# A change to a kernel

A Trainium2 kernel in raw Bass. Each change is traced through the code before it is run; then its result is given, and at the end why.

## The inputs

From the reference program:

~~~python
D_MODEL = 1024
BATCH = 1
SEQ = 256
DEPTH = 2
CHUNK = 64
Q_BLOCK = 128
LN_EPS = 1e-5
SB_HEADS = 8
SB_HEAD_DIM = 64
SB_WIDTH = SB_HEADS * SB_HEAD_DIM
RET_HEADS = 4
RET_HEAD_DIM = 128
RET_WIDTH = RET_HEADS * RET_HEAD_DIM
EVEN_IN = 3 * SB_WIDTH + 4 * RET_WIDTH
EVEN_MIX = SB_WIDTH + RET_WIDTH
DIFF_HEADS = 8
DIFF_HEAD_DIM = 64
DIFF_V_DIM = 2 * DIFF_HEAD_DIM
DIFF_QK = DIFF_HEADS * 2 * DIFF_HEAD_DIM
DIFF_VW = DIFF_HEADS * DIFF_V_DIM
ODD_IN = 2 * DIFF_QK + DIFF_VW
N_GROUPS = 4
EXPERTS_PER_GROUP = 8
N_EXPERTS = N_GROUPS * EXPERTS_PER_GROUP
TOP_K = 2
EXPERT_FF = 512
MOE_BLOCK = 128
N_EVEN = (DEPTH + 1) // 2
N_ODD = DEPTH // 2
GRID_W = 64
CTX_LEN = 256
N_MIXERS = 4
EPS = 1e-6
ROPE_THETA = 10000.0
NEG_INF = -1e30
HEAD_DIM = 64
D_FF = -(-(8 * D_MODEL) // (3 * 256)) * 256
SWA_HEADS = D_MODEL // HEAD_DIM
SWA_KV_HEADS = 4
SWA_WINDOW = 128
NA_HEADS = D_MODEL // HEAD_DIM
NA_KH = 8
NA_KW = 16
NA_QCB = 16
NA_SLAB = 2 * NA_KW
MLA_HEADS = 16
MLA_NOPE = 64
def setup_inputs(seed=0):
    out = dict(first_inputs(seed))
    for name, value in second_inputs(seed + 1).items():
        if name != "x":
            out[name + "_2"] = value
    return out
def setup_inputs(seed=0):
    import zlib
    import numpy as np
    out = dict(_drawn_inputs(seed))
    spreads = {}
    factors = {'b_ada': 2.813,
     'ret_gn_g': 8.0,
     'lambda_q1': 3.441,
     'lambda_k1': 5.108,
     'lambda_q2': 3.379,
     'lambda_k2': 4.735,
     'diff_subln_g': 8.0,
     'moe_b_group': 8.0,
     'moe_b_router': 5.877,
     'b_ada_2': 4.385,
     'g_mix_2': 8.0,
     'g_ffn_2': 2.67,
     'swa_g_q_2': 8.0,
     'swa_g_k_2': 8.0,
     'swa_sink_2': 8.0,
     'na_g_q_2': 8.0,
     'na_g_k_2': 8.0,
     'na_rpb_2': 8.0}
    for name, (base, spread) in spreads.items():
        noise = np.random.default_rng([zlib.crc32(name.encode()), seed]).standard_normal(out[name].shape)
        drawn = base * np.exp(spread * noise) if base else spread * noise
        out[name] = __import__('jax').numpy.asarray(drawn.astype(out[name].dtype))
    for name, factor in factors.items():
        out[name] = (out[name] * factor).astype(out[name].dtype)
    return out
~~~

## The kernel

This version passes the check below. Parts that the changes do not touch are left out, as marked.

~~~python
from contextlib import ExitStack
import numpy as np
import concourse.bass as bass
from concourse import mybir
F32 = mybir.dt.float32
I32 = mybir.dt.int32
ALU = mybir.AluOpType
ACT = mybir.ActivationFunctionType
AX_X = mybir.AxisListType.X
P = 128
D = 1024
KT = D // P
S = 256
DEPTH = 2
ALPHA = (2.0 * DEPTH) ** 0.25
EPS_LN, EPS_RMS = 1e-5, 1e-6
SB_HEADS, RET_HEADS, DIFF_HEADS = 8, 4, 8
N_GROUPS, PER_GROUP = 4, 8
N_EXPERTS = N_GROUPS * PER_GROUP
FF = 512
D_FF = 2816
FFT = D_FF // P
HQ, HKV = 16, 4
WINDOW = 128
CHUNK = 64
NEG = -1e30
LAMBDA_INIT = 0.8 - 0.6 * float(np.exp(-0.3))
GRID_W, NA_KH, NA_KW, NA_ROWS = 64, 8, 16, S // 64
RING = 12
SLOT = 2048
BLK = 32
# ... lines 32 to 38 stand in the diff
MAX_BLOCKS = 32
MAX_GROUPS = MAX_BLOCKS // GRP
INFO = 1 + RANKED + MAX_BLOCKS
RANK_STEPS = ((4, 8, 12, 16, 20, 24, 26, 28), (1, 2, 3, 4, 8, 12, 16, 24))
def rank_tables(l):
    home, room = np.zeros(RANKED + 1), np.zeros(RANKED + 1)
    for i, ranks in enumerate(PASS_RANKS[l]):
        for j, r in enumerate(ranks):
            room[r] = P // len(ranks)
            home[r] = P * i + room[r] * j - BLK * r
    edge = np.array(RANK_STEPS[l])
# ... lines 50 to 57 stand in the diff
                  ("quad", 224), ("swap", P), ("iota", P), ("sbmask", 384), ("namask", 64),
                  ("thresh", 8), ("gthresh", 2 * MAX_GROUPS), ("rev", 2 * N_EXPERTS), ("rstep", 2 * 8),
                  ("rcoef", 2 * 16), ("halfcol", 2), ("one", 1), ("eps_ln", 1),
                  ("eps_rms", 1), ("pid", 1)):
    CONST[_name] = (_at, _at + _w)
    _at += _w
CONST_W = _at
X_BANKS, CTX_BANKS, ALL_BANKS = (0, 1, 2, 3, 4), (5, 6, 7), tuple(range(8))
CHUNKS = -(-FFT // 4)
U_DVE = 6
NORM_PAIRS = (4, 0, 1, 2, 3)
def gate_up(n, up):
    if n < FFT // 4 * 4:
        return 2 * (n // 4) + up, n % 4
    return 2 * (FFT // 4), n % 4 + 2 * up
def context_steps():
    steps = [("sq", 0), ("rms", 0)]
    steps += [("q", i) for i in range(8)] + [("k", 0), ("k", 1), ("v", 0), ("v", 1)]
    steps += [("nrm", 0), ("nrm", 1), ("swap", 0)] + [("nrm", j) for j in range(2, 5)]
    steps += [("head", n) for n in range(HQ + 5)]
    steps += [("out", i) for i in range(8)] + [("sq", 1), ("rms", 1)]
    for c in range(CHUNKS):
        n = range(4 * c, min(4 * c + 4, FFT))
        steps += [("gate", i) for i in n] + [("up", i) for i in n] + [("down", 4 * c + j) for j in range(4)]
    steps += [("sq", 2), ("rms", 2)]
    for p in range(4):
        steps += [("k3", 2 * p), ("k3", 2 * p + 1)] + [("nrm3", p - 1)] * (p > 0)
    steps += [("v3", 0), ("nrm3", 3)] + [("v3", i) for i in range(1, 8)]
    return steps
COLS = {}
_at = 0
for _name, _w in (("c", KT), ("c2", KT), ("cc", KT), ("ln1_g", 2 * KT), ("ln1_b", 2 * KT), ("ln2_g", 2 * KT),
                  ("ln2_b", 2 * KT), ("b_ada", 4 * 48), ("ret_g", RET_HEADS), ("subln", 1), ("g_mix", 2 * KT),
                  ("g_ffn", 2 * KT), ("swa_gq", 1), ("swa_gk", 1), ("na_gq", 1), ("na_gk", 1), ("sink", HQ),
                  ("lam", 4), ("b_route", 2 * 36)):
    COLS[_name] = (_at, _at + _w)
    _at += _w
COLS_W = _at
def shape_constants():
    p = np.arange(P)
    q = np.arange(P)
    c = np.zeros((P, CONST_W), np.float32)
    def put(name, value):
        a, b = CONST[name]
        c[:, a:b] = value
    put("ident", np.eye(P))
    put("ones", 1.0)
    put("blk64", (p[:, None] // 64 == p[None, :] // 64))
    rot = np.zeros((P, P))
    for m in range(P):
        if m % 32 < 16:
            rot[m + 16, m] = -1.0
        else:
            rot[m - 16, m] = 1.0
    put("rot", rot)
    put("before", (p[:, None] < p[None, :]))
    quad = np.zeros((P, 224))
    quad[p, 96 + p % 32] = 1.0
    put("quad", quad)
    put("swap", np.roll(np.eye(P), 64, 1))
    put("iota", np.arange(P)[None, :])
    diag = np.where(p[:, None] < q[None, :], 0.0, NEG)
    put("sbmask", np.concatenate([diag, np.zeros((P, P)), diag], 1))
    qc = p % GRID_W
    kc = np.arange(GRID_W)
    start = np.clip(qc - NA_KW // 2, 0, GRID_W - NA_KW)
    put("namask", np.where((kc[None] >= start[:, None]) & (kc[None] < start[:, None] + NA_KW), 0.0, NEG))
    put("thresh", BLK * np.arange(8)[None, :])
    rev = np.tile(np.arange(N_EXPERTS)[::-1], (2, 1))
    rev[0, list(FIXED)] = 32 * (2 * S + 1) * np.arange(1, 1 + GRP)[::-1]
    put("rev", rev.reshape(1, -1))
    put("gthresh", np.concatenate([np.where(np.arange(MAX_GROUPS) > 0, P * n // BLK + GRP * np.arange(MAX_GROUPS), -1)
                                   for n in PASSES])[None, :])
    put("rstep", np.concatenate(RANK_STEPS)[None, :])
    put("rcoef", np.concatenate([rank_tables(l) for l in range(2)])[None, :])
    put("halfcol", np.stack([p < 64, p >= 64], 1) * 0.125)
    put("one", 1.0)
    put("eps_ln", EPS_LN)
    put("eps_rms", EPS_RMS)
    put("pid", p[:, None])
# ... lines 138 to 160 left out
def build(nc, a, out):
    ctx = ExitStack()
    with ctx:
# ... lines 164 to 167 left out
        ring = sb("ring", [P, RING, SLOT])
# ... lines 169 to 192 left out
        first = res[:, 1].rearrange("p k s -> p (k s)")
        decay = first[:, 0:1536].rearrange("p (h w) -> p h w", w=384)
        after = first[:, 1920:2048]
# ... lines 196 to 280 left out
        moe_end = []
        moe_banks = []
        tile0, slot0 = {}, {}
        loads = []
        state = {"t": 0, "n": 0, "x": ALL_BANKS, "at": 0, "ctx": 0}
        per_pos = [0] * RING
# ... lines 287 to 299 left out
        def new_load(src, rel):
            r = state["n"] % RING
            per_pos[r] += 1
            loads.append((r, per_pos[r], src, rel))
            state["n"] += 1
        def job(name, tiles, sources=(), release=None):
            tile0[name] = state["t"]
            slot0[name] = len(loads)
# ... lines 308 to 311 left out
                by_tile = release is None or i == len(sources) - 1
                new_load(src, ("tile", state["t"] - 1) if by_tile else ("down", release + i + 1))
        def panel(w, g):
            return [w[g, half].rearrange("p (k n) -> p k n", n=512) for half in range(2)]
        ada_nth = {}
        def ada_jobs(L, g0, g1):
            w = a["w_ada"][L] if L < 2 else a["w_ada_2"][L - 2]
            for g in range(g0, g1):
                ada_nth[L, g] = len(ada_nth)
                job(f"ada{L}.{g}", 1, panel(w, g))
        dot_at, dot_nth = {}, {}
        def dot_jobs(L, s0, s1):
            w = a["w_ada_t"][L] if L < 2 else a["w_ada_2_t"]
            for i in range(s0, s1):
                dot_nth[L, i] = len(dot_nth) + 1
                dot_at[L, i] = len(loads)
                new_load(w[i if L < 2 else i - 8].rearrange("p (k n) -> p k n", n=D), ("dots", dot_nth[L, i]))
        todo = context_steps()
        points = {}
        ctile, cslot, clast = {}, {}, {}
        phase_at = {}
        def context_sources(kind, i):
            def pair(name, g):
                return (name, g), a[name][g, 0].rearrange("p (k n) -> p k n", n=2 * P)
            if kind == "q":
                return pair("ctx_qkv", i // 2)
            if kind in ("k", "v"):
                return pair("ctx_qkv", 4 if kind == "k" else 5)
            if kind == "out":
                return pair("ctx_out", i // 2)
            if kind in ("gate", "up"):
                return pair("ctx_gate_up", (i + FFT * (kind == "up")) // 2)
            if kind == "down":
                c, j = i // 4, i % 4
                if 4 * c + 4 > FFT:
                    return ("ctx_down", c, 0), a["w_down_2"][0, 2 * c].rearrange("p (k n) -> p k n", n=D)
                return ("ctx_down", c, j // 2), a["ctx_down"][j // 2, c].rearrange("p (k n) -> p k n", n=512)
            if kind == "k3":
                return pair("ctx_kv3", i // 2)
            if kind == "v3":
                return pair("ctx_kv3", 4 + i // 2)
            return None, None
        def ctx_plan(*point):
            if len(point) == 1:
                return CTX_PLAN.get(point[0], 0)
            l, i, at = point
            at = ("g", 0, 1, 2, 3, "t", 4, 5, "s").index(at)
            return int(MOE_PLAN[l][i][at], 16)
        def ctx_tile(name, i):
            ctile[name, i] = new_tile(CTX_BANKS[state["ctx"] % len(CTX_BANKS)])
            state["ctx"] += 1
        def ctx_jobs(*point):
            n = ctx_plan(*point)
            points[point], todo[:n] = todo[:n], []
            for kind, i in points[point]:
                if kind == "head":
                    if i < HQ:
                        ctx_tile("S", i)
                    if i % 2 and i >= 5:
                        ctx_tile("O", (i - 5) // 2)
                    if 3 <= i < HQ + 3:
                        ctx_tile("T", i - 3)
                elif kind != "sq":
                    ctx_tile(kind, i)
                key, src = context_sources(kind, i)
                if key:
                    if key not in cslot:
                        cslot[key] = len(loads)
                        new_load(src, ("context", key))
                    clast[key] = ctile[kind, i]
        def expert_jobs(l):
            moe_banks.append([last_in[b] for b in X_BANKS])
            for i, ranks in enumerate(PASS_RANKS[l]):
                ctx_jobs(l, i, "g")
                for ph in range(6):
                    phase_at[l, i, ph] = len(loads)
                    for rank in ranks:
                        new_load((l, rank, ph), ("phase", 6 * i + ph + 1))
                    ctx_jobs(l, i, ph)
                    if ph == 3:
# ... lines 392 to 398 stand in the diff
                release=(L - 2) * (FFT // 2 - 1))
        job("spread0", 2)
        ada_jobs(0, 0, 2)
        dot_jobs(0, 4, 8)
        job("adafin0a", 1)
        job("even.0", 4, panel(a["even_w_in"][0], 0))
        dot_jobs(0, 8, 12)
        job("even.1", 4, panel(a["even_w_in"][0], 1))
        dot_jobs(0, 12, 16)
        job("sbS0", 4)
        job("even.2", 2, panel(a["even_w_in"][0], 2))
        dot_jobs(0, 16, 18)
        ada_jobs(2, 0, 1)
        job("sbR0", 4)
        job("even.3", 4, panel(a["even_w_in"][0], 3))
        dot_jobs(0, 18, 20)
        ada_jobs(2, 1, 2)
        job("sbO0", 2)
        job("sbS1", 4)
        job("even.4", 4, panel(a["even_w_in"][0], 4))
        dot_jobs(0, 20, 22)
        ada_jobs(2, 2, 3)
        job("sbR1", 4)
        job("even.5", 2, panel(a["even_w_in"][0], 5))
        dot_jobs(0, 22, 24)
        ada_jobs(2, 3, 4)
        job("sbO1", 2)
        job("retS", 4)
        job("even.6", 4, panel(a["even_w_in"][0], 6))
        job("adafin2a", 1)
        job("retO", 4)
        ada_jobs(2, 4, 6)
        job("retM", 2)
        ada_jobs(2, 6, 8)
        job("retV", 2)
        ada_jobs(2, 8, 10)
        ctx_jobs("even")
        ada_jobs(2, 10, 12)
        job("out0.0", 4, panel(a["even_w_out"][0], 0))
        job("adafin2b", 1)
        job("out0.1", 4, panel(a["even_w_out"][0], 1))
        x_banks(X_BANKS)
        ada_jobs(1, 0, 2)
        job("ln0a", 2)
        ada_jobs(1, 2, 4)
        job("adafin1a", 1)
        ctx_jobs("ln0a")
        job("route0", 1 + 4)
        ctx_jobs("route0a")
        job("route0c", 1)
        ctx_jobs("route0b")
        job("route0d", 2)
        expert_jobs(0)
        job("ln0b", 2)
        ctx_jobs("ln0b")
        x_banks(ALL_BANKS)
        for g in range(6):
            job(f"odd.{g}", 2 if g >= 4 else 4, panel(a["odd_w_in"][0], g))
            if g == 0:
                job("spread1", 2)
            if g < 4:
                dot_jobs(1, 8 + 4 * g, 12 + 4 * g)
        job("lam", 1)
        for n in range(DIFF_HEADS + 3):
            if n < DIFF_HEADS:
                job(f"dS{n}", 2)
            if n % 2 and n < 8:
                ada_jobs(3, n // 2, n // 2 + 1)
            if 2 <= n < DIFF_HEADS + 2:
                job(f"dT{n - 2}", 1)
            if n >= 3:
                job(f"dO{n - 3}", 1)
        job("dV", 4)
        for g in range(2):
            job(f"out1.{g}", 4, panel(a["odd_w_out"][0], g))
        job("adafin3a", 1)
        x_banks(X_BANKS)
        job("ln1a", 2)
        ctx_jobs("ln1a")
        job("route1", 1 + 4)
# ... lines 479 to 485 left out
        for L in (2, 3):
# ... lines 487 to 489 left out
            if L == 2:
                ctx_jobs("rms2a")
                assert not todo, todo
# ... lines 493 to 539 left out
            return tile2["rot", i]
        def GU(L, n, up=False):
            g, i = gate_up(n, up)
            return tile0[f"gu{L}.{g}"] + i
        def nsq(i, width=S):
            return X(1024 + 512 * (i % 2), width)
        filled = [sem(f"bank{i}_filled") for i in range(8)]
        moved = [sem(f"bank{i}_moved") for i in range(8)]
        loaded = [sem(f"slot{i}_loaded") for i in range(RING)]
        mloaded = [[sem(f"moe{l}_slot{i}_loaded") for i in range(RING)] for l in range(2)]
        down_used = sem("down_slot_used")
        cols_in = sem("parameters_loaded")
        const_in = sem("constants_loaded")
        first_in = sem("first_stack_loaded")
        second_in = sem("context_loaded")
        rope_in = sem("rope_loaded")
        cond_done = sem("condition_ready")
        condrep_done = sem("condition_copied")
        spread_done = sem("condition_diagonal_ready")
        dots_done = sem("modulation_dots_ready")
        ident_in = sem("identity_loaded")
        mod_done = sem("modulation_ready")
        u_act, u_dve = sem("u_by_act"), sem("u_by_dve")
        x_act = sem("residual_by_act")
        xs_done = sem("residual_scaled")
        sq_act = sem("squares_by_act")
        cent_done = sem("centred_by_dve")
        sb_d, sb_e, sb_sp, sb_a, sb_w = (sem(f"sb_{n}") for n in ("negabs", "log", "softplus", "exponent", "weights"))
        ret_done = sem("retention_ready")
        soft_z, soft_e, soft_p = sem("scores_shifted"), sem("exponentials_ready"), sem("probabilities_ready")
        lam_p = sem("lambda_products")
        o_done = sem("attention_output_ready")
        nrm_q = sem("head_normed")
        nrm_done = sem("head_rotated")
        bias_in = [sem(f"bias{i}_loaded") for i in range(4)]
        route_dve = sem("routing_ready")
        route_act = sem("routing_exponentials")
        info_done = sem("block_table_ready")
        moe = []
        for l in range(2):
            moe.append({n: sem(f"moe{l}_{n}") for n in (
                "selected", "gathered", "xg_by_act", "xg_by_dve", "phase", "silu", "hidden", "turned", "turned_out",
                "y_by_act", "y_by_dve", "spread_ready", "scattered", "summed", "step")})
        chain_v, chain_a = sem("dve_step"), sem("act_step")
        chain_adac = sem("modulation_sums_turned")
        res_ready = sem("residual_complete")
        nsq_done = sem("head_squares_ready")
        wroute_in = sem("router_weights_loaded")
        out_done = sem("output_stored")
        dist_in, x_in = sem("distances_loaded"), sem("input_loaded")
        c_sq, c_cent, c_u = sem("ctx_squares"), sem("ctx_scaled"), sem("ctx_modulated")
        c_nsq, c_nrm, c_nsq3, c_nrm3 = (sem(f"ctx_{n}") for n in (
            "head_squares", "head_normed", "second_key_squares", "second_key_normed"))
        c_z, c_e, c_p = sem("ctx_maxima"), sem("ctx_exponentials"), sem("ctx_probabilities")
        def is_filled(eng, t):
            eng.wait_ge(filled[bank_of[t]], nth[t])
        def is_moved(eng, t):
            eng.wait_ge(moved[bank_of[t]], nth[t])
        def T(name, i=0):
            return tile0[name] + i
        def B(t):
            return bank[bank_of[t]]
        block = ctx.enter_context(nc.Block())
        @block.sync
        def _(sp):
            def expert_load(l, e, ph, r, landed):
                at = slice(e, e + 1) if isinstance(e, int) else bass.ds(e - 1, 1)
                if ph < 4:
                    w = a["moe_w1"] if ph < 2 else a["moe_w3"]
                    src = w[l, at, ph % 2].rearrange("a p (k n) -> p (a k) n", n=512)
                else:
                    src = a["moe_w2"][l, at, ph - 4].rearrange("a p (k n) -> p (a k) n", n=D)
                dst = ring[:, r, :].rearrange("p (k n) -> p k n", n=src.shape[2])
                sp.dma_start(dst, src).then_inc(landed, 16)
            def expert_id(at):
                return sp.value_load(info[0:1, at], min_val=1, max_val=N_EXPERTS)
            def left_over(l):
                m = moe[l]
                sp.wait_ge(info_done, 2 * l + 2)
                more = sp.value_load(info[0:1, 0:1], min_val=1, max_val=MAX_GROUPS)
# ... lines 620 to 626 stand in the diff
                return more
            held = {}
            more = None
            for n, (r, count, src, _) in enumerate(loads):
                if n in moe_end:
                    more = left_over(moe_end.index(n))
                behind = [l for l in range(2) if moe_end[l] <= n < moe_end[l] + RING]
                if behind:
                    l = behind[0]
                    sp.wait_ge(moe[l]["phase"], more * 6 + (6 * PASSES[l] - 2 + (n - moe_end[l]) // GRP))
                elif n >= RING:
                    kind, v = loads[n - RING][3]
                    if kind == "tile":
                        is_filled(sp, v)
                    elif kind == "context":
                        is_filled(sp, clast[v])
                    elif kind == "dots":
                        sp.wait_ge(dots_done, v)
                    elif kind == "phase":
                        sp.wait_ge(moe[loads[n - RING][2][0]]["phase"], v)
                    else:
                        sp.wait_ge(down_used, v)
                if isinstance(src, tuple):
                    l, rank, ph = src
                    if n == phase_at[l, 1 if l == 0 else 0, 0]:
                        sp.wait_ge(info_done, 2 * l + 1)
                    if l == 0 and rank < GRP:
                        held[rank] = FIXED[rank]
                    elif ph == 0:
                        held[rank] = expert_id(slice(1 + rank, 2 + rank))
                    expert_load(l, held[rank], ph, r, loaded[r])
                else:
                    dst = ring[:, r, :].rearrange("p (k n) -> p k n", n=src.shape[2])
                    sp.dma_start(dst, src).then_inc(loaded[r], 16)
            for i in range(8):
                is_moved(sp, T("down3", i))
            sp.dma_start(out, x).then_inc(out_done, 16)
            sp.wait_ge(out_done, 16)
        @block.tensor
        def _(pe):
            def open_tile(t):
                if ahead[t] is not None:
                    is_moved(pe, ahead[t])
                return B(t)
            def mm(o, l, r, start=True, stop=True):
                return pe.matmul(o, l, r, start=start, stop=stop, skip_group_check=True)
            def slot(n):
                r, count, src, _ = loads[n]
                pe.wait_ge(loaded[r], 16 * count)
                return ring[:, r, :].rearrange("p (k n) -> p k n", n=src.shape[2])
            def panel_slots(name):
                n = slot0[name]
                s0, s1 = slot(n), slot(n + 1)
                return lambda k: (s0, s1)[k // 4][:, k % 4]
            def ada(L, g0, g1):
                pe.wait_ge(condrep_done, 1)
                for g in range(g0, g1):
                    t = T(f"ada{L}.{g}")
                    b = open_tile(t)
                    w = panel_slots(f"ada{L}.{g}")
                    for k in range(KT):
                        j = k % 4
                        r = mm(b[32 * j:32 * j + 32, :], condrep[:, k, :], w(k), start=k < 4, stop=k >= 4)
                    r.then_inc(filled[bank_of[t]], 1)
            def ada_sums(L, part):
                t = T(f"adafin{L}{part}")
                b = open_tile(t)
                a0, a1 = SUMMED[L, part == "b"]
                pe.wait_ge(chain_adac, 1 + ada_nth[L, a1 // 4 - 1])
                lo = CONST["quad"][0]
                for q in range(4):
                    r = mm(b[:, 0:2 * (a1 - a0)], const[:, lo + 96 - 32 * q:lo + 224 - 32 * q],
                           adac[:, q, a0:a1].rearrange("p a c -> p (a c)"), start=q == 0, stop=q == 3)
                r.then_inc(filled[bank_of[t]], 1)
            def project(name, rhs, width, tiles=4, first_tile=0, w=None):
                w = w or panel_slots(name)
                for i in range(tiles):
                    t = T(name, first_tile + i)
                    b = open_tile(t)
                    for k in range(KT):
# ... lines 707 to 806 left out
                            one_tile(ctile["S", i], lambda o: [
                                (o[:, S * b:S * b + S], cq[at, i // 2, P * b:P * b + P], keys) for b in range(2)])
# ... lines 809 to 839 left out
                            is_moved(pe, ctile["up", 4 * c + f])
# ... lines 841 to 1048 left out
            def experts(l):
# ... lines 1050 to 1052 left out
                def one_pass(i, experts, slot_of, ctx):
# ... lines 1054 to 1065 left out
                    for ph in range(4):
                        o = bank[2 + ph // 2]
                        w = [slot_of(ph, j).rearrange("p (k n) -> p k n", k=4) for j in range(experts)]
                        for k in range(4):
                            for j in range(experts):
                                at = slice(rows_ * j, rows_ * j + rows_)
                                r = mm(o[at, :], xg[:, 4 * (ph % 2) + k, at], w[j][:, k],
                                       ph % 2 == 0 and k == 0, ph % 2 == 1 and k == 3)
                        r.then_inc(m["phase"], 1)
                        ctx(ph)
# ... lines 1076 to 1081 left out
                    for ph in (4, 5):
                        w = [slot_of(ph, j).rearrange("p (k n) -> p k n", k=2) for j in range(experts)]
                        for k in range(2):
                            f = 2 * (ph - 4) + k
# ... lines 1086 to 1090 left out
                        r.then_inc(m["phase"], 1)
                        ctx(ph)
# ... lines 1093 to 1101 left out
                for i, ranks in enumerate(PASS_RANKS[l]):
                    experts = len(ranks)
                    def ranked(ph, j):
                        r, count = loads[phase_at[l, i, ph] + j][0:2]
# ... lines 1106 to 1109 left out
                n = pe.value_load(info[0:1, 0:1], min_val=1, max_val=MAX_GROUPS)
                with pe.Fori(0, n) as i:
                    def left_over(ph, j):
                        r = (moe_end[l] + GRP * ph + j) % RING
                        pe.wait_ge(mloaded[l][r], 16 * (2 * i + (1 if ph < 3 else 2)))
                        return ring[:, r, :]
                    one_pass(i + PASSES[l], GRP, left_over, lambda at: None)
                pe.wait_ge(m["summed"], 4 * n + (4 * PASSES[l] + 1))
# ... lines 1118 to 1273 left out
        def _(act):
# ... lines 1275 to 1350 left out
                            t = ctile["S", i]
# ... lines 1352 to 1392 left out
            def even():
                modulate(0, 0)
                act.dma_start(first, a["first"]).then_inc(first_in, 16)
# ... lines 1396 to 1452 left out
            def experts(l):
# ... lines 1454 to 1466 left out
                def one_pass(i, ctx):
# ... lines 1468 to 1473 left out
                    act.wait_ge(m["phase"], 6 * i + 2)
# ... lines 1475 to 1482 left out
                    act.wait_ge(m["phase"], 6 * i + 6)
# ... lines 1484 to 1486 left out
                for i in range(PASSES[l]):
                    one_pass(i, lambda at: ctx(l, i, at))
                act.wait_ge(info_done, 2 * l + 2)
                n = act.value_load(info[0:1, 0:1], min_val=1, max_val=MAX_GROUPS)
                with act.Fori(0, n) as i:
                    one_pass(i + PASSES[l], lambda at: None)
# ... lines 1493 to 1589 left out
            act.wait_ge(loaded[loads[3][0]], 16)
            act.dma_start(const[:, 2 * P:CONST_W], a["const"][:, 2 * P:CONST_W]).then_inc(const_in, 16)
            act.wait_ge(loaded[loads[5][0]], 16)
# ... lines 1593 to 1602 left out
        def _(dve):
# ... lines 1604 to 1638 left out
            def dots(L, s0, s1):
                n = {0: 0, 1: 0 if s0 < 8 else 1, 3: 2}[L]
                for i in range(s0, s1):
                    r, count, _, _ = loads[dot_at[L, i]]
# ... lines 1643 to 1702 left out
                            t = ctile["S", i]
# ... lines 1704 to 1928 left out
            def routing(l):
# ... lines 1930 to 1933 left out
                def new(*dims):
# ... lines 1935 to 1937 left out
                    assert at["n"] <= 2048
# ... lines 1939 to 2028 left out
                step(dve.tensor_tensor_scan(end, nblk, zero32, float(P * PASSES[l] // BLK), ALU.add, ALU.add))
# ... lines 2030 to 2058 left out
                first_block = P * PASSES[l] // BLK
# ... lines 2060 to 2064 left out
                step(tt(tb_[0:1, 0, 0:MAX_GROUPS], end[0:1, 31:32].broadcast_to([1, MAX_GROUPS]), K("gthresh")[0:1, MAX_GROUPS * l:MAX_GROUPS * l + MAX_GROUPS],
                        ALU.is_gt))
                step(dve.tensor_reduce(fl[0:1, 0:1], tb_[0:1, 0, 0:MAX_GROUPS], AX_X, ALU.add))
# ... lines 2068 to 2070 left out
            def experts(l):
# ... lines 2072 to 2088 left out
                def one_pass(i, ctx):
# ... lines 2090 to 2106 left out
                    dve.wait_ge(m["phase"], 6 * i + 4)
# ... lines 2108 to 2110 left out
                    dve.wait_ge(m["phase"], 6 * i + 6)
# ... lines 2112 to 2118 left out
                for i in range(PASSES[l]):
                    one_pass(i, lambda at: ctx(l, i, at))
                n = dve.value_load(info[0:1, 0:1], min_val=1, max_val=MAX_GROUPS)
                with dve.Fori(0, n) as i:
                    one_pass(i + PASSES[l], lambda at: None)
                cnt["xs"] += 1
                dve.wait_ge(m["summed"], 4 * n + (4 * PASSES[l] + 1))
# ... lines 2126 to 2257 left out
        def _(pool):
# ... lines 2259 to 2270 left out
            pool.dma_start(dist, a["first"][:, 1536:1920]).then_inc(dist_in, 16)
# ... lines 2272 to 2285 left out
def lay_out(inputs):
# ... lines 2287 to 2296 left out
        per = SLOT // n
# ... lines 2298 to 2309 left out
    const, first, rope = shape_constants()
    arrays = {"cols": np.ascontiguousarray(np.concatenate(parts, 1)), "const": const, "first": first, "rope": rope}
# ... lines 2312 to 2321 left out
    order = sorted(((gate_up(n, up), up, n) for n in range(FFT) for up in (0, 1)))
# ... lines 2323 to 2348 left out
~~~

## The check

Each version is built for the chip and then run in the instruction-level simulator with its race detector on. The run must end, and the outputs must be finite and agree with the reference within bounds. A version can fail by a data race, a semaphore race, a deadlock, NaN or inf, wrong values, a read of memory that it has not written, or a refusal by the build. The simulator fills memory that was never written with NaN and refuses most reads of bytes that still belong to an earlier tile.

## Change 1, to the kernel above

~~~diff
--- before.py
+++ after.py
@@ -32,7 +32,7 @@
 GRP = 4
 PASS_RANKS = (
     tuple(tuple(range(4 * i, 4 * i + 4)) for i in range(7)),
-    ((4, 5, 6, 7), (0,), (8, 9, 10, 11), (1,), (12, 13, 14, 15), (2, 3), (16, 17, 18, 19), (20, 21, 22, 23)))
+    ((4, 5, 6, 7), (8, 9, 10, 11), (0,), (12, 13, 14, 15), (16, 17, 18, 19), (2, 3), (20, 21, 22, 23), (1,)))
 FIXED = tuple(PER_GROUP * g for g in range(N_GROUPS))
 RANKED = max(sum(map(len, v)) for v in PASS_RANKS)
 PASSES = tuple(len(v) for v in PASS_RANKS)
@@ -50,8 +50,8 @@
     return np.concatenate([v[edge - 1] - v[edge] for v in (home, room)])
 CTX_PLAN = {"even": 2, "ln0a": 2, "route0a": 2, "route0b": 4, "ln0b": 4, "ln1a": 2, "route1a": 2, "route1b": 4,
             "ln1b": 4, "rms2a": 2}
-MOE_PLAN = (("221111110", "111111111", "111111111", "111211112", "211112121", "212111122", "112100000"),
-            ("211211200", "000000011", "001112111", "000000011", "020021101", "000001011", "011111011", "211100000"))
+MOE_PLAN = (("021121111", "111211111", "111111211", "111212111", "111111111", "111111111", "111121111"),
+            ("112121111", "111111100", "000000000", "002111111", "111111101", "001001011", "011111100", "000000000"))
 CONST = {}
 _at = 0
 for _name, _w in (("ident", P), ("ones", P), ("blk64", P), ("rot", P), ("before", P),
@@ -392,7 +392,7 @@
                         ctx_jobs(l, i, "t")
                 ctx_jobs(l, i, "s")
             moe_end.append(len(loads))
-            assert all(isinstance(v[2], tuple) for v in loads[-RING:])
+            assert all(v[3][0] in ("phase", "context") for v in loads[-RING:]) and MAX_GROUPS <= 8
         def down_jobs(L):
             v = a["w_down_2"]
             job(f"down{L}", 8, [v[L - 2, i].rearrange("p (k n) -> p k n", n=D) for i in range(FFT // 2)],
@@ -620,7 +620,17 @@
                 with sp.Fori(0, more) as i:
                     e = [expert_id(bass.ds(1 + RANKED + GRP * i + j, 1)) for j in range(GRP)]
                     for ph in range(6):
-                        sp.wait_ge(m["phase"], 6 * i + (6 * PASSES[l] + ph - 2))
+                        freed, first = 6 * PASSES[l] + ph - 2, 1
+                        for j in range(GRP if ph < 3 else 0):
+                            kind, v = loads[moe_end[l] - RING + GRP * ph + j][3]
+                            if kind == "context":
+                                is_filled(sp, clast[v])
+                            else:
+                                first = max(first, v)
+                        if ph < 3 and first < freed:
+                            sp.wait_ge(m["phase"], 6 * i + first + (freed - first) * ((i + 7) >> 3))
+                        else:
+                            sp.wait_ge(m["phase"], 6 * i + freed)
                         for j in range(GRP):
                             r = (moe_end[l] + GRP * ph + j) % RING
                             expert_load(l, e[j], ph, r, mloaded[l][r])
~~~

### Trace

1. The diff, in order.
 - `PASS_RANKS[1]`: the order of the eight layer-1 passes changes. It feeds `rank_tables`, `expert_jobs`, ring loads and the pass loops.
 - `MOE_PLAN`: redistributes context steps over passes; touches ring slots, context banks 5 to 7 and `points`.
 - The assert: the last 12 loads may now be context loads; `MAX_GROUPS <= 8` is added.
 - `left_over`: the SP wait before the first 12 left-over loads changes; touches `m["phase"]`, `filled[...]` and ring slots.

2. Counts for hunk 1. Before: 4+1+4+1+4+2+4+4 = 24 ranks in 8 passes. After: 4+4+1+4+4+2+4+1 = 24 in 8. `RANKED` stays 28, `PASSES` stays (7, 8), and `INFO`, `gthresh` and `first_block` keep their values.

3. Where does a rank live? `home[r] = P * i + room[r] * j - BLK * r`, so `home[r] + 32 r` is the row where the expert of rank r starts. The new layer-1 values:
 - ranks 4 to 7, i=0: -128; ranks 8 to 11, i=1: 128-256 = -128.
 - rank 0, i=2: 256 (room 128).
 - ranks 12 to 15, i=3: 384-384 = 0; ranks 16 to 19, i=4: 512-512 = 0.
 - rank 2, i=5: 640-64 = 576; rank 3: 640+64-96 = 608.
 - ranks 20 to 23, i=6: 768-640 = 128.
 - rank 1, i=7: 896-32 = 864.
 Entry 24 and above: 0.

4. Are those values what reaches the chip? The table is stored only as differences: `np.concatenate([v[edge - 1] - v[edge] for v in (home, room)])`, with `edge = np.array(RANK_STEPS[l])`. For layer 1 the edges are `(1, 2, 3, 4, 8, 12, 16, 24)`, which no hunk alters. `rcoef` and `rstep` carry the differences and edges. A function that is zero from 24 on is recovered as the sum of the differences over edges above r, which is exact only if every change of value sits on a listed edge.

5. The old table as a control. Old home: 4 to 7 at i=0 gives -128; 8 to 11 at i=2 gives 0; 12 to 15 at i=4 gives 128; 16 to 19 at i=6 gives 768-512 = 256; 20 to 23 at i=7 gives 896-640 = 256. The value at 20 did not change, so omitting edge 20 was exact. This also confirms the reading of the eight edges: every other change was listed.

6. The new table. Between rank 19 (0) and rank 20 (128) the value changes by 128, and 20 is not an edge. Summing from the top: edge 24 gives v[23]-v[24] = 128, so ranks 16 to 23 all read 128. Edge 16 gives 0-0 = 0, so ranks 12 to 15 read 128 where 0 is meant. Edge 12 gives -128-0, so ranks 8 to 11 read 0 where -128 is meant. Edge 8 gives 0, so ranks 4 to 7 read 0 too. Rank 0 ends at 384 where 256 is meant. Every rank below 20 is 128 rows, one whole pass, too high. The room column is unharmed: ranks 4 to 23 all have 32.

7. The consequence by rank. Rank 4: 0+128 = row 128, in pass 1, whose weights are loaded for rank 8 (`new_load((l, rank, ph), ...)` takes ranks from `PASS_RANKS`). Rank 8: row 256, in pass 2, which runs rank 0. Rank 0: row 384, in pass 3. Ranks 2 and 3: rows 768 and 832, overlapping ranks 20 to 23 at 768 to 895. Rank 1: row 864+128+32 = 1024, where the left-over region starts (`P * PASSES[l]`). Tokens meet other experts' weights, and some rows are claimed twice. The lines in `routing` that apply `rcoef` are left out, but both its inputs and the unchanged edges are printed, and step 5 shows the encoding being used without slack.

8. Hunk 2: step counts. Layer-0 rows: 10+10+10+11+9+9+10 = 69; old 10+9+9+11+12+13+5 = 69. Layer 1: 11+7+0+8+8+4+6+0 = 44; old 10+2+8+2+7+3+7+5 = 44. With 2+2+2+4 before layer 0, 4+2+2+4 between and 4+2 after, the total is 10+69+12+44+6 = 141. `context_steps` gives 2+8+4+6+21+8+2+5*12+8+2+20 = 141, so `assert not todo` holds.

9. Hunks 3 and 4: could SP wait in the Fori on a context tile that PE reaches only after the loop? Layer 0 ends after 79 steps, i.e. at step 78, gate 11. The last pass's loads from the tail backwards: gate pair (10,11), four ph5, four ph4, gate pair (8,9), the down pair loaded at step 73, one ph3. Each of those keys has its last tile at step 78 or earlier, so `clast` lies before the loop. Layer 1 ends after 135 steps at v3 1; its last 12 loads are six of the single-rank pass 7, four ph5 of pass 6, and two more. The v3 pair (0,1) is finished at step 134. No cycle here.

10. The left-over wait arithmetic. `(i + 7) >> 3` is 0 at i=0, 1 at i=1 (8>>3), 1 at i=7 (14>>3); `MAX_GROUPS` is 32//4 = 8. At i=0 the wait is `first`, the largest phase count among the replaced loads. From i=1 it is 6i + `freed`; ph 0 replaces ph 3 of the previous trip, whose phase count is 6(i-1)+6*PASSES+4 = 6i+6*PASSES-2, equal to `freed`. For ph>=3 the slot was ph-3 of the same trip: 6i+6*PASSES+ph-2, again equal. A ring slot is not overwritten early on these lines.

11. Ring residues: `(moe_end[l] + GRP * ph + j) % RING` equals that of `moe_end[l] - RING + GRP * ph + j` for ph<3, so the inspected load is the one in that slot.

12. Weighing. The new waits close in steps 9 to 11. The missing edge at 20 depends on no schedule: the layer-1 placement tables are off by a pass for twenty of twenty-four ranks. Weights and gathered rows stay real, finite memory on the printed lines, so the forecast is finite outputs that disagree with the reference. A lesser possibility is an unwritten or doubly written row being reported first.

Verdict before the run: it gives wrong values (chance of passing: 4 in 100).

### Result

The version failed with a data race.

~~~text
RaceCondition: Single-core race (core 0)
WRITE(ring) without proper synchronization with prior op WRITE(ring) that updates slot9_loaded to 352, but this WRITE only waited on slot9_loaded >= 336. Both are SDMA packets (numbered per (queue, engine) ring, over the whole run, in the order their producers registered them): prior is packets on HWDGE queue of SP (qSPDynamicHW) engines 0,1,2,3,4,5,6,7,8,9,10,11,12,13,14,15 (#261 on engine 0); current is packets on HWDGE queue of SP (qSPDynamicHW) engines 0,1,2,3,4,5,6,7,8,9,10,11,12,13,14,15 (#273 on engine 0): same ring (engine 0), but no packet from #261 up to (not including) #273 carries  [cut]
Prior Instruction I-1020 :  SP DMACopy wait:S[moe0_phase]>=39 out=[dt.float32@ring_set+18432:[[24576, 128], [1, 2048]], R64[SP_bcreg0_lo:SP_bcreg0_hi]] in=[dt.float32@in_moe_w2_set:R[SP_tmp_968][[2048, 128], [1, 2048]], R64[SP_bcreg0_lo:SP_bcreg0_hi]] queue=qSPDynamicHW mode=Copy oob_is_err=True cce_op=AluOpType.bypass single_packet=False ant_dge_precooked=True  update:S[slot9_loaded]+=16
Current Instruction I-1163 :  SP DMACopy out=[dt.float32@ring_set+18432:[[24576, 128], [1, 2048]], R64[SP_bcreg0_lo:SP_bcreg0_hi]] in=[dt.float32@in_moe_w1_set:R[SP_tmp_1161][[2048, 128], [1, 2048]], R64[SP_bcreg0_lo:SP_bcreg0_hi]] queue=qSPDynamicHW mode=Copy oob_is_err=True cce_op=AluOpType.bypass single_packet=False ant_dge_precooked=True  update:S[moe0_slot9_loaded]+=16
~~~

## Trying a fix

The message: a left-over `moe_w1` load overwrites ring slot 9 while the `moe_w2` load that raises `slot9_loaded` to 352 is covered only to 336. Counting loads gives `moe_end[0]` = 266; load 261 is rank 24 of pass 6, ph 5, released at phase 42. Its replacement is ph 1, j 3. Context load 265 shifts the window, so that group has `first` = 42 but `freed` = 41. `first < freed` fails and the added `else` waits for 41: step 10's claim for i=0 fails there. Ph 0 has 41 against 40, shielded only by the gate-pair wait. The wait needs the larger count. Separately, steps 4 to 7 show edge 20 missing; `home` is equal across edge 16, so 20 can replace it in eight entries.

~~~diff
--- before.py
+++ after.py
@@ -40,5 +40,5 @@
 MAX_GROUPS = MAX_BLOCKS // GRP
 INFO = 1 + RANKED + MAX_BLOCKS
-RANK_STEPS = ((4, 8, 12, 16, 20, 24, 26, 28), (1, 2, 3, 4, 8, 12, 16, 24))
+RANK_STEPS = ((4, 8, 12, 16, 20, 24, 26, 28), (1, 2, 3, 4, 8, 12, 20, 24))
 def rank_tables(l):
     home, room = np.zeros(RANKED + 1), np.zeros(RANKED + 1)
@@ -631,5 +631,5 @@
                             sp.wait_ge(m["phase"], 6 * i + first + (freed - first) * ((i + 7) >> 3))
                         else:
-                            sp.wait_ge(m["phase"], 6 * i + freed)
+                            sp.wait_ge(m["phase"], 6 * i + max(first, freed))
                         for j in range(GRP):
                             r = (moe_end[l] + GRP * ph + j) % RING
~~~

Phase 42 follows PE's use of load 261, so count 352 is covered. Later trips wait for at most `6 * i + 42`, which the previous trip already supplies, so no cycle arises. Layer 1 has `first` at 42, 44 and 48 against 46, 47 and 48, so its waits stay as they were. The eight edges now hold every change of `home` and `room`, with unchanged widths. The remaining risk is a hidden fault in the moved context steps, whose code is largely left out. Chance of passing: 82 in 100.

The patched version passed the check.

The run confirms that the race report is gone and the outputs agree; no hunk was tested alone, and nothing ran on a chip. The `max` cures the overwrite, but on later layer-0 trips ph 0 and ph 1 each wait one phase longer than needed. "Later trips wait for at most `6 * i + 42`" holds only for layer 0's ph 0 to 2; its ph 3 to 5 wait for up to `6 * i + 45`. What the edge hunk does to the outputs rests on the lines of `routing` that apply `rcoef`, which are left out. An assert could tie `RANK_STEPS` to `PASS_RANKS`.

## Why change 1 failed

A ring slot may be rewritten only after the load that it holds has been used, so SP's waits, taken together, must imply that load's release. The old plan and the old assert kept context loads out of the last twelve, and the last pass of each layer had four ranks, which made the fixed lag `freed` exact.

A chip could be harmed: PE could read the wrong weights. The Trainium skill's DMA page also states that two DMAs on one queue are not ordered in their writes.

The trace in hindsight. Step 10 went wrong. It said "At i=0 the wait is `first`", but `if ph < 3 and first < freed` picks that wait only when `first` is the smaller. The case `first > freed` was never tried. Its conclusion that no slot is overwritten early, and step 12's "The new waits close in steps 9 to 11", are false for the same reason. Step 9 had already listed layer 0's tail; the printed releases, `("phase", 6 * i + ph + 1)`, only had to be set beside it.

Steps 4 to 6 hold: rank 20 needs an edge. The patched version lists 20 in place of 16, where `home` is 0 on both sides and `room` is 32. The wrong-value outcome was not run on its own, since the race in layer 0 came first.

To carry over. When a change mixes other loads into a ring whose waits assume a fixed lag, write each replaced load's own release count beside the count waited for. Try both outcomes of any comparison that chooses the wait.
